# Hybrid transformer layer with delta-rule heads, sparse softmax attention and gated MLP

A Trainium2 kernel in Tile, and a series of changes to it. Each change is traced through the code, then its result is given.

The kernel runs one layer over 1024 tokens: projections, four delta-rule heads, four pairs of softmax heads with near and strided far keys, an output projection and a gated MLP. Large products split each operand into a high and a low part and add three matmuls in PSUM. The work is written as Python generators that `Weave` interleaves by an estimate of time, and every matmul and transpose that `mm` and `tp` issue carries an issue-order token, so the PE follows the order of the code. Tiles come from pools whose tags have fixed slot counts, and intermediate results are parked in DRAM tiles. Data dependencies get generated semaphores, and `after` adds ordering edges where the schedule needs them.

## The inputs

The reference program's inputs, by name, type and shape:

~~~text
x: float32 [1, 1024, 1024]
norm1_w: float32 [1, 1024]
w_in: float32 [1, 1024, 3592]
conv_qkv_w: float32 [1, 4, 1536]
a_log: float32 [1, 4]
dt_bias: float32 [1, 4]
gdn_norm_w: float32 [1, 128]
w_out: float32 [1, 1024, 1024]
norm2_w: float32 [1, 1024]
w_up: float32 [1, 1024, 5632]
ffn_conv_w: float32 [1, 3, 5632]
w_down: float32 [1, 2816, 1024]
final_norm_w: float32 [1024]
~~~

## The kernel

This version passes the check below. Parts that the changes do not touch are left out, as marked.

~~~python
import numpy as np
from contextlib import ExitStack
import concourse.bass as bass
import concourse.tile as tile
from concourse import mybir
F32 = mybir.dt.float32
F32R = mybir.dt.float32r
AF = mybir.ActivationFunctionType
OP = mybir.AluOpType
AX = mybir.AxisListType
PSUM = bass.MemoryType.PSUM
DRAM = bass.MemoryType.DRAM
P = 128
S = 1024
KT = 8
H = 4
NCH = 8
FT = 22
NEG = -1.0e30
APART = 0.5
KSLACK = 1.0
EPS = 1e-6
SLOTS = {"kT": 2, "kU": 2, "dv": 2, "dw": 2, "kt": 4, "uy": 5, "qa": 4, "ev": 2, "go": 2, "Xa": 7, "Xb": 9}
TURNS = {"kT*": ("kT", "kU"), "dv*": ("dv", "dw"), "X": ("Xa",) * 7 + ("Xb",) * 9}
HTAGS = ("kU", "kU", "dw", "dw", "kt", "kt", "kt", "kt", "uy", "uy", "uy", "uy", "uy", "qa", "qa", "qa", "qa",
# ... lines 26 to 28 left out
PTAGS = ("Xb",) * 9 + ("Xa",) * 2
TOKEN = "pe"
SLACK = 3.0
HOP = 0.5
ASLACK = 1.2
MSLACK = 1.5
PSLACK = 0.5
TSLACK = -1.0, -1.1
SSLACK = -1.0
URGENT = 400
VISITS = ((("a0",),), (("a1", "b0"),), (("a2", "b1"), ("c0",)), (("a3", "b2"), ("c1", "d0")),
          (("b3",), ("c2", "d1")), (("c3", "d2"),), (("d3",),))
VISITS = [[[(s[0], int(s[1])) for s in run] for run in visit] for visit in VISITS]
DENSE = ([("k", 3), ("V", 0), ("V", 1)] + [(c, h) for h in range(4) for c in "qv"]
# ... lines 43 to 53 left out
    def add(self, level, gen):
        self.streams.append([self.pe, level, len(self.streams), gen])
    def slot(self, tile, tag, bufs):
        ring = self.rings.setdefault(tag, [])
        name = tile.tensor.name
        self.ready[name] = self.used.get(ring[-bufs], 0.0) if len(ring) >= bufs else 0.0
        ring.append(name)
        return tile
    def slot_free(self, tag, bufs):
        ring = self.rings.get(tag, [])
        return self.used.get(ring[-bufs], 0.0) - self.pe if len(ring) >= bufs else 0.0
# ... lines 65 to 73 left out
    def product(self, us, out, *ins):
        names = [a.tensor.name for a in ins] + [out.tensor.name]
        self.pe = max([self.pe] + [self.ready.get(n, 0.0) for n in names]) + us
        for n in names:
            self.used[n] = max(self.used.get(n, 0.0), self.pe + 0.25)
        self.made[out.tensor.name] = self.pe + 0.25
    def need(self, *tiles, slack=0.0):
        return max([0.0] + [self.ready.get(t.tensor.name, 0.0) for t in tiles]) - self.pe + slack
    def until(self, name):
        while name not in self.done:
            yield 0.3
# ... lines 85 to 101 left out
class Engine:
    def __init__(self, wv, eng, name, fixed, per, lag=0.28, first=None):
        self.args = wv, eng, name, fixed, per, lag, first
    def __getattr__(self, op):
        wv, eng, name, fixed, per, lag, first = self.args
        def call(*a, **kw):
# ... lines 108 to 113 left out
            wv.account(name, us, aps[:1] + acc, aps[1:], lag)
            if first is None:
                return getattr(eng, op)(*a, **kw)
            with first(offset=URGENT):
                return getattr(eng, op)(*a, **kw)
        return call
def hybrid_layer(tc, I, out):
    nc = tc.nc
    wv = Weave()
    ve = Engine(wv, nc.vector, "vector", 0.07, 0.00105)
    ac = Engine(wv, nc.scalar, "scalar", 0.12, 0.00085)
    uv = Engine(wv, nc.vector, "vector", 0.07, 0.00105, first=tc.high_priority)
    ua = Engine(wv, nc.scalar, "scalar", 0.12, 0.00085, first=tc.high_priority)
    po_ = Engine(wv, nc.gpsimd, "gpsimd", 0.15, 0.0021)
    sy = Engine(wv, nc.sync, "sync", 0.05, 0.00142, 2.2)
    sa = Engine(wv, nc.scalar, "actq", 0.05, 0.00142, 2.2)
    es = ExitStack()
    cp = es.enter_context(tc.tile_pool(name="cp", bufs=1))
    wp = es.enter_context(tc.tile_pool(name="wp", bufs=1))
    lp = es.enter_context(tc.tile_pool(name="lp", bufs=1))
    sp = es.enter_context(tc.tile_pool(name="sp", bufs=1))
    pp_ = es.enter_context(tc.tile_pool(name="pp", bufs=2, space=PSUM))
    dp = es.enter_context(tc.tile_pool(name="dp", bufs=1, space=DRAM))
    def tile_(pool, shape, dt, name, tag, bufs):
        return wv.slot(pool.tile(list(shape), dt, name=name, tag=tag, bufs=bufs), tag, bufs)
    turns = {}
    def A(name, tag, dt=F32, shape=(P, 1024)):
        if tag in TURNS:
            i = turns[tag] = turns.get(tag, -1) + 1
            tag = TURNS[tag][i % len(TURNS[tag])]
        return tile_(lp, shape, dt, name, tag, SLOTS[tag])
    def X(name, dt=F32R):
        return A(name, "X", dt)
    def const(name, shape, src=None):
        t = cp.tile(list(shape), F32, name=name)
        if src is not None:
            sy.dma_start(t, src)
        return t
    order = mybir.DependencyInfo(mybir.DependencyClass.NoSync, mybir.DependencyReason.DATA)
    def after(inst, anchor, reason="keeps a slot free until it is needed"):
        tc.add_manual_dep(inst.ins, anchor.ins.name, order, reason=reason)
    def mm(dst, lhs, rhs, us, start=True, stop=True, **kw):
        tc.stamp_issue_order_token(nc.tensor.matmul(dst, lhs, rhs, start=start, stop=stop, **kw).ins, TOKEN)
        wv.product(us, dst, lhs, rhs)
    def tp(dst, src, idt=None, us=0.11):
        tc.stamp_issue_order_token(nc.tensor.transpose(dst, src, ident if idt is None else idt).ins, TOKEN)
        wv.product(us, dst, src)
    def mm3(dst, lhs, rhs, first, last, **kw):
        us = 0.2135 * rhs[0].shape[-1] / 512
        mm(dst, lhs[0], rhs[0], us, first, False, **kw)
        mm(dst, lhs[0], rhs[1], us, False, False, **kw)
        mm(dst, lhs[1], rhs[0], us, False, last, **kw)
    last = {}
    def split(src, hi, lo):
        last["whi"] = ac.activation(hi, src, AF.Copy)
        return ve.tensor_tensor(lo, src, hi.bitcast(F32), op=OP.subtract)
    def raw_weight(src, n=1024):
        st = tile_(wp, [P, n], F32, "wst", "wst", 2)
        sy.dma_start(st, src)
        return st
    def weight(src, n=1024, st=None, spare=False):
        if st is None:
            st = raw_weight(src, n)
# ... lines 177 to 193 left out
    def wk(src, st=None):
        return [t.rearrange("p (k m) -> p k m", k=KT) for t in weight(src, st=st)]
    n1 = const("n1", [P, KT])
    sa.dma_start(n1, I["n1"])
    mhalf = const("mhalf", [P, NCH])
    ve.memset(mhalf, -0.5)
    phalf = const("phalf", [P, NCH])
    ve.memset(phalf, 0.5)
    def rsqrt(dst, src, n):
        po_.tensor_tensor(dst, src, mhalf[:, :n], op=OP.pow)
    mixer = dp.tile([8, P, S], F32, name="mixer")
    mdram = dp.tile([H, 32, 1024], F32, name="mdram")
    gdram = dp.tile([NCH * H, P], F32, name="gdram")
    xdram = dp.tile([H, 32, 1024], F32, name="xdram")
    xtdram = dp.tile([H, 32, 1024], F32, name="xtdram")
    apark = dp.tile([4, 2, P, S], F32, name="apark")
    vpark = dp.tile([S, 512], F32, name="vpark")
    qpark = dp.tile([H, P, S], F32, name="qpark")
    atpark = dp.tile([H, P, S], F32, name="atpark")
    xpark = dp.tile([KT, P, S], F32, name="xpark")
    upark = dp.tile([FT, P, S], F32, name="upark")
    def bank(tag, name="ps"):
        return tile_(pp_, (P, 512), F32, name, tag, 2)
    def next_bank(tag, *tiles, slack=0.0):
        while max(wv.need(*tiles), wv.slot_free(tag, 2)) + slack > 1e-3:
            yield max(wv.need(*tiles), wv.slot_free(tag, 2)) + slack
        return bank(tag)
    def half(i):
        return slice(i * 512, i * 512 + 512)
    def v8(t):
        return t.rearrange("p (c t) -> p c t", c=NCH)
    warm = tile_(sp, [P, P], F32, "warm", "r1", 1)
    ve.memset(warm, 1.0)
    xs, xts = [], []
    acc = A("acc", "go")
    wk0 = []
    def split_x(xt, k, sl):
        hi, lo = xs[k]
        if k == 0:
            mid = sl.start + 256
            ve.tensor_scalar(hi[:, mid:sl.stop], xt[:, mid:sl.stop], n1[:, k:k + 1], None, op0=OP.mult)
            inst = ua.activation(hi[:, sl.start:mid], xt[:, sl.start:mid], AF.Copy, scale=n1[:, k:k + 1])
        else:
            inst = ua.activation(hi[:, sl], xt[:, sl], AF.Copy, scale=n1[:, k:k + 1])
        if k == 0:
            after(inst, his[0] if sl.start else whis[0], "in the order of arrival")
        if k == 1:
            after(inst, whis[1], "the weights come first")
        his[k:] = [inst]
        lo_of[0] = uv.scalar_tensor_tensor(lo[:, sl], xt[:, sl], n1[:, k:k + 1], hi[:, sl].bitcast(F32), op0=OP.mult,
                                           op1=OP.subtract)
    def split_first(src, hi, lo):
        whis.append(ua.activation(hi, src, AF.Copy))
        if len(whis) == 3:
            after(whis[2], his[1], "in the order of arrival")
        return uv.tensor_tensor(lo, src, hi.bitcast(F32), op=OP.subtract)
    his, los, lo_of, sqs, whis = [], [], [None], [], []
    def square(k, hi, lo):
        sq = A("sq", "qa")
        late = "the products wait for the splits first"
        after(ac.activation(sq, xts[k], AF.Square), hi, late)
# ... lines 255 to 358 left out
    beta = sp.tile([P, NCH, H], F32, name="beta")
    gc = sp.tile([P, NCH, H], F32, name="gc")
    ngam = sp.tile([P, NCH, H], F32, name="ngam")
    ngc = sp.tile([P, NCH, H], F32, name="ngc")
    def gates():
# ... lines 364 to 378 left out
        ba = sp.tile([P, NCH, 8], F32, name="ba")
# ... lines 380 to 384 left out
        zt = sp.tile([P, NCH, H], F32, name="zt")
        ve.tensor_tensor(zt, ba[:, :, H:], dtb[:, None, :].to_broadcast([P, NCH, H]), op=OP.add)
        az = sp.tile([P, NCH, H], F32, name="az")
# ... lines 388 to 391 left out
        ea = sp.tile([P, H], F32, name="ea")
        ac.activation(ea, alog, AF.Exp)
        g = sp.tile([P, NCH, H], F32, name="g")
# ... lines 395 to 407 left out
        wv.done.add("gates")
    def scaled(pair, name, by_class=False, tag="ev", t=None, hs=(0, 1)):
        if t is None:
            t = A(name, tag)
# ... lines 412 to 421 left out
    kends = {}
    def conv_silu(xr, j, name, tag):
        y = A(name, tag)
        ac.activation(y, xr, AF.Copy, scale=gcw[:, j, 3:4])
# ... lines 426 to 436 left out
        return y
    def silu2(xr, name):
        y = A(name, "ev")
        ac.activation(y, xr, AF.Tanh, scale=0.5)
        ve.scalar_tensor_tensor(y, y, 1.0, xr, op0=OP.add, op1=OP.mult)
        return y
    def small(name, bufs=2):
        return tile_(sp, (P, NCH), F32, name, name, bufs)
    G = [dict() for _ in range(H)]
    T = {}
    gated = {}
    def first_keys():
        xr = [scaled(pst[2 * h:2 * h + 2], "xr", tag=("ev", "ev", "qa")[h]) for h in range(3)]
        for h in range(3):
            T["k", h] = conv_silu(xr[h], 4 + h, "kT", "kT*")
            wv.add(3, kprep(h))
            yield wv.need(T["k", h])
    def dense():
# ... lines 455 to 468 left out
        def take():
            w = nxt.pop()
            i = place[0] = place[0] + 1
            if i < len(srcs):
                nxt.append(weight(None, st=raw.pop(), spare=i >= 17))
            if i + 1 < len(srcs):
                raw.append(raw_weight(srcs[i + 1]))
            return w
# ... lines 477 to 494 left out
        for i, col in enumerate(DENSE):
# ... lines 496 to 503 left out
            for hh in range(2):
                pt = bank("hf")
                yield wv.need(pt, *w)
                for k in range(KT):
                    mm3(pt, [t[:, k, :] for t in w], [t[:, half(hh)] for t in xs[k]], k == 0, k == KT - 1)
                    yield 0.0
                pair.append(pt)
                if hh == 0:
                    xr = A("aqkv" if kind == "a" else "xr", "go" if kind == "k" else "ev")
                scaled(pair, "xr", kind == "a", t=xr, hs=(hh,))
            if kind == "k":
                T["k", h] = conv_silu(xr, 4 + h, "kT", "kT*")
                wv.add(3, kprep(h))
            elif kind == "q":
                q = conv_silu(xr, h, "qT", "qa")
                wv.add(4, qprep(h, q))
            elif kind == "v":
                v = conv_silu(xr, 8 + h, "vT", "qa")
                wv.add(4, vprep(h, v))
            elif kind == "z":
                og = gated[h] = A("og", "kT*")
                sy.dma_start(og, mixer[h])
                ve.tensor_tensor(og, og, silu2(xr, "zz"), op=OP.mult)
            else:
                sy.dma_start(apark[h, col[2]], xr)
                wv.done.add(col)
        wv.done.add("dense")
    def tokens(src, dst, scale=None, ss=None):
        for hh in range(2):
            pt = yield from next_bank("atr", src)
            for c in range(4):
                i = 4 * hh + c
                tp(pt[:, c * P:(c + 1) * P], src[:, i * P:(i + 1) * P])
            if dst is not None and scale is None:
                ua.activation(dst[:, half(hh)], pt, AF.Copy)
            for c in range(4):
                i = 4 * hh + c
                if scale is not None:
                    ua.activation(dst[:, i * P:(i + 1) * P], pt[:, c * P:(c + 1) * P], AF.Copy,
                                         scale=scale[:, i:i + 1])
                if ss is not None:
                    sq = tile_(sp, [P, P], F32, "sq", ("osq", "w2", "w3", "r2", "r3", "w1", "r1", "w0")[i], 1)
                    ua.activation(sq, pt[:, c * P:(c + 1) * P], AF.Square, accum_out=ss[:, i:i + 1])
        return dst
    def kprep(h):
        d = G[h]
        kT = T["k", h]
        yield from wv.until("gates")
        yield wv.need(gc)
        dec = A("dec", ("dv", "dw")[h % 2])
        gend = small("gend")
        gel = small("gel")
        rows = gdram.rearrange("(c h) t -> h c t", h=H)[h]
        sy.dma_start(v8(dec), bass.AP(tensor=rows.tensor, offset=rows.offset, ap=[[0, P]] + list(rows.ap)))
        po_.affine_select(v8(dec), v8(dec), pattern=[[0, NCH], [1, P]], compare_op=OP.is_ge, fill=NEG,
                                base=0, channel_multiplier=-1)
        late = "the rows may come later than the keys"
        after(ve.tensor_copy(gel, v8(dec)[:, :, P - 1]), kends[h][1], late)
        def decays():
            for c in range(NCH):
                inst = ac.activation(v8(dec)[:, c, :], v8(dec)[:, c, :], AF.Exp, bias=ngc[:, c, h:h + 1])
                after(inst, kends[h][0], late)
                if h:
                    after(inst, last["whi"], "products wait for the weights first")
        if h == 0:
            decays()
        ve.tensor_tensor(gend, gel, gc[:, :, h], op=OP.subtract)
        eg = small("eg")
        ac.activation(eg, gend, AF.Exp)
        ge = small("ge", 4)
        ac.activation(ge, gel, AF.Exp)
        yield wv.need(kT, slack=SLACK + 1.5 * (h == 0))
        ssk = small("ssk")
        d["ktok"] = yield from tokens(kT, A("ktok", "kt"), None, ssk)
        if h:
            decays()
        ve.tensor_scalar(ssk, ssk, 4.0 * EPS, None, op0=OP.add)
        nk = small("nk", 4)
        po_.tensor_tensor(nk, ssk, phalf, op=OP.pow)
        bp = small("bp", 4)
        ve.reciprocal(bp, ssk)
        ve.tensor_tensor(bp, bp, beta[:, :, h], op=OP.mult)
        ke = small("ke", 4)
        ve.tensor_tensor(ke, bp, eg, op=OP.mult)
        um = A("um", "uy", shape=(P, NCH, P))
        for c0 in range(0, NCH, 4):
            pt = yield from next_bank("atr", slack=KSLACK * (c0 == h == 0))
            for c in range(4):
                cs = slice((c0 + c) * P, (c0 + c + 1) * P)
                mm(pt[:, c * P:(c + 1) * P], kT[:, cs], kT[:, cs], 0.215)
            for c in range(4):
                i = c0 + c
                ve.scalar_tensor_tensor(um[:, i, :], pt[:, c * P:(c + 1) * P], bp[:, i:i + 1],
                                               dec[:, i * P:(i + 1) * P], op0=OP.mult, op1=OP.mult)
        md = mdram[h].rearrange("(c r) (j i) -> r j c i", r=4, j=32)
        for r in range(4):
            b = slice(32 * r, 32 * r + 32)
            sy.dma_start(md[r], um[b, :, b])
        d.update(kT=kT, dec=dec, ge=ge, nk=nk, bp=bp, ke=ke, um=um)
        wv.done.add(("k", h))
        if all(("k", i) in wv.done for i in range(H)):
            forward_sub()
# ... lines 606 to 630 left out
    def vprep(h, vT):
        yield from wv.until(("q", h))
        yield wv.need(vT, slack=SLACK)
        G[h]["vtok"] = yield from tokens(vT, A("vtok", ("dv", "dw")[h % 2]), G[h]["nk"])
        wv.done.add(("v", h))
# ... lines 636 to 677 left out
        def v3(b, n):
            return b[:, :NCH * n].rearrange("p (c j) -> p c j", c=NCH)
        def step_a(h, c, o):
            for a, b in halves:
                mm(o[b, c, :], yts[h][a, c, b], x64[h][a, c, 0:32], 0.016)
        def step_b(h, c, o):
            for a, b in halves:
                mm(o[a, c, :], w1[h][b, c, :], yts[h][b, c, b], 0.016)
            b = halves[0][1]
            mm(o[b, c, :], yts[h][b, c, b], w1[h][b, c, :], 0.016)
        def step_c(h, c, o):
            mm(o[up, c, :], yts[h][lo, c, up], x64[h][lo, c, :], 0.076)
        def step_d(h, c, o):
            mm(o[lo, c, :], w2[h][up, c, :], yts[h][up, c, up], 0.076)
        def move_a(h, o):
            w = w1[h] = tile_(sp, [P, NCH, 32], F32, "w1", "t2", 2)
            ac.activation(w[halves[0][1]], o[halves[0][1]], AF.Copy)
            ve.tensor_copy(w[halves[1][1]], o[halves[1][1]])
        def move_b(h, o):
            for a, b in halves:
                ac.activation(yts[h][a, :, b], o[a], AF.Copy, scale=-1.0)
            ve.tensor_scalar(x64[h][32:64, :, 0:32], o[32:64], -1.0, None, op0=OP.mult)
        def move_c(h, o):
            w = w2[h] = tile_(sp, [P, NCH, 64], F32, "w2", "t2", 2)
            ac.activation(w[up], o[up], AF.Copy)
        def move_d(h, o):
            ve.tensor_scalar(yts[h][lo, :, up], o[lo], -1.0, None, op0=OP.mult)
            G[h]["yt"] = yts[h]
            wv.done.add(("m", h))
# ... lines 707 to 723 left out
    def chain_load(h, s):
        t = A("qat", "go" if s == 1 and h < 2 else "qa", shape=(P, 2, 512))
        sy.dma_start(t[:, 0, :], qpark[h][:, half(s)])
        sy.dma_start(t[:, 1, :], atpark[h][:, half(s)])
        return t
    ct = []
    def chain(h):
# ... lines 731 to 743 left out
        for c in range(NCH):
# ... lines 745 to 768 left out
            if c < NCH - 1:
# ... lines 770 to 772 left out
                if c == 0:
                    uv.tensor_copy(sn, ps[:, 2 * P:3 * P])
                else:
                    uv.scalar_tensor_tensor(sn, st, ge[:, c:c + 1], ps[:, 2 * P:3 * P], op0=OP.mult, op1=OP.add)
            yield wv.need(w, qa, slack=HOP)
            po = yield from next_bank("atr")
            if c:
                mm(po[:, P:2 * P], qT, st, 0.215)
            mm(po[:, :P], at, w, 0.215)
            ua.activation(vtok[:, cs], po[:, :P], AF.Copy, scale=rq[:, c:c + 1])
            if c:
                uv.scalar_tensor_tensor(vtok[:, cs], po[:, P:2 * P], gq[:, c:c + 1], vtok[:, cs], op0=OP.mult,
                                        op1=OP.add)
            if c < NCH - 1:
                st = sn
            if c % 4 == 3:
                osq = tile_(sp, [P, 4, P], F32, "osq", "t2", 2)
                hs = half(c // 4)
                ac.activation(osq.rearrange("p c d -> p (c d)"), vtok[:, hs], AF.Square)
                ve.tensor_reduce(out=ms[:, c - 3:c + 1], in_=osq, op=OP.add, axis=AX.X)
            wv.done.add(("c", h, c))
        ve.tensor_scalar(ms, ms, 1.0 / 128, EPS, op0=OP.mult, op1=OP.add)
        rsqrt(ms, ms, NCH)
        po_.tensor_tensor(v8(vtok), v8(vtok), ms[:, :, None].to_broadcast([P, NCH, P]), op=OP.mult)
        wv.add(1, finish(h, vtok))
    def finish(h, osb):
        for hh in range(2):
            pt = yield from next_bank("atr", osb)
            for c in range(4):
                i = 4 * hh + c
                tp(pt[:, c * P:(c + 1) * P], osb[:, i * P:(i + 1) * P])
            ot = tile_(sp, [P, 512], F32, "ot", "t2", 2)
            ac.activation(ot, pt, AF.Copy, scale=gw2)
            sy.dma_start(mixer[h][:, half(hh)], ot)
        wv.done.add(("o", h))
    def by_block(t):
        return t.rearrange("p (n c u) -> p n c u", n=NCH, c=4)
    def att_load(pi):
        qT, kT = [A(nm, "uy") for nm in ("qT", "kT")]
        for i, t in enumerate((qT, kT)):
            sy.dma_start(t, apark[pi, i])
        vn, vc = A("vn", "kt"), A("vc", "kt")
        cols = slice(pi * P, (pi + 1) * P)
        by_class = vpark.rearrange("(n u c) d -> c u n d", n=NCH, c=4)
        for c in range(4):
            sy.dma_start(v8(vn)[32 * c:32 * c + 32], by_class[c][:, :, cols])
        rows = vpark.rearrange("(b p c) d -> b p c d", b=2, c=4)
        for b in range(2):
            sy.dma_start(vc.rearrange("p (b c d) -> p b c d", b=2, c=4)[:, b], rows[b][:, :, cols])
        return qT, kT, vn, vc
    HALVES = (slice(0, 64), slice(64, 128))
    def attention():
        for h in range(2):
            yield from wv.until(("c", h, NCH - 1))
        mk = A("mk", "go", shape=(P, 448))
        sy.dma_start(mk, I["mk"])
        for h in range(H):
            yield from wv.until(("o", h))
        for g in range(2):
            yield from wv.until(("V", g))
        yield from wv.until(("a", 0, 1))
        cur = att_load(0)
        def scores(pair, slack):
            for it, tag in zip(pair, ("asc", "atr")):
                n = it["n"]
                it["k0"] = max(n - 1, 0) * P
                it["near"] = (n + 1) * P - it["k0"]
                it["far"] = max(n - 1, 0) * 32
                it["wd"] = it["far"] + it["near"]
                it["ps"] = [bank(tag) for _ in range(2)]
            yield wv.need(*pair[0]["ps"], slack=slack)
            yield wv.need(pair[0]["q"], pair[0]["k"])
            for it in pair:
                n, k0, far, wd = it["n"], it["k0"], it["far"], it["wd"]
                for e, er in enumerate(HALVES):
                    mm(it["ps"][e][:, far:wd], it["q"][er, n * P:(n + 1) * P], it["k"][er, k0:k0 + wd - far],
                       0.00085 * (wd - far))
            for it in pair:
                n, far = it["n"], it["far"]
                for c in range(4 if far else 0):
                    o = slice(32 * c, 32 * c + 32)
                    for e, er in enumerate(HALVES):
                        mm(it["ps"][e][o, :far].rearrange("p (n u) -> p n u", u=32),
                           it["q"][er, n * P + 32 * c:n * P + 32 * c + 32], by_block(it["k"])[er, :far // 32, c, :],
                           0.00022 * far, tile_position=(64 * e, 32 * c))
                softmax(it)
        def softmax(it):
            pss, wd = it.pop("ps"), it["wd"]
            sm = it["sm"] = A("sm", "dv*", shape=(P, 2, 512))
            mx = tile_(sp, [P, 4], F32, "mx", "mx", 4)
            mn, den = mx[:, :2], mx[:, 2:]
            for e in range(2):
                uv.tensor_tensor_reduce(out=sm[:, e, :wd], in0=pss[e][:, :wd], in1=mk[:, 448 - wd:], scale=-0.125,
                                        scalar=-NEG, op0=OP.add, op1=OP.min, accum_out=mn[:, e:e + 1])
            for e in range(2):
                ua.activation(sm[:, e, :wd], sm[:, e, :wd], AF.Exp, bias=mn[:, e:e + 1], scale=-1.0,
                              accum_out=den[:, e:e + 1])
            it["den"] = den
        def ready_to_turn(pair):
            return max(wv.need(it["sm"], slack=t) for it, t in zip(pair, TSLACK))
        def turn(pair):
            pts = A("pt", "dv*", shape=(P, 2, 2, 256))
            for b, (it, tag) in enumerate(zip(pair, ("asc", "atr"))):
                sm, near, far, u, den = it["sm"], it["near"], it["far"], it["u"], it["den"]
                nn, nf = near // P, -(-far // P)
                pt = it["pt"] = pts[:, b]
                pps = [bank(tag) for _ in range(2)]
                pvs = [pp.rearrange("p (e i t) -> p e i t", e=2, t=64) for pp in pps]
                for e in range(2):
                    for i in range(nn + nf):
                        o = far + i * P if i < nn else (i - nn) * P
                        for pv, rr in zip(pvs, HALVES):
                            tp(pv[:, e, i, :], sm[rr, e, o:o + P], ident[rr, rr], 0.055)
                copies = uv.tensor_copy, lambda dst, src: ua.activation(dst, src, AF.Copy)
                for pv, rr, copy in zip(pvs, HALVES, copies):
                    copy(pt.rearrange("p e (i t) -> p e i t", t=P)[:, :, :nn, rr], pv[:, :, :nn, :])
                    for i in range(nf):
                        rows = min(it["far"] - i * P, P)
                        copy(it["pb"][i][:rows, :, u, rr], pv[:rows, :, nn + i, :])
                rd = it["rd"] = tile_(sp, [P, P], F32, "rd", ("r0", "r1", "w0", "w1")[u], 1)
                uv.reciprocal(den, den)
                po_.tensor_copy(rd.rearrange("p (e d) -> p e d", e=2), den[:, :, None].to_broadcast([P, 2, 64]))
        def spread(pair):
            g = pair[0]["g"]
            yield wv.need(g["rb"], *[it["rd"] for it in pair])
            for it in pair:
                tp(g["rb"][:, it["u"] * P:(it["u"] + 1) * P], it["rd"])
            if pair[1]["u"] == 3:
                g["rT"] = tile_(sp, [P, 512], F32, "rT", "t2", 2)
                ac.activation(g["rT"], g["rb"], AF.Copy)
        def values(pair):
            po = pair[0]["g"]["po"]
            yield wv.need(po, pair[0]["pt"], slack=-PSLACK)
            for it in pair:
                u = it["u"]
                for i in range(it["near"] // P):
                    for e, er in enumerate(HALVES):
                        mm(po[er, u * P:(u + 1) * P], v8(it["vn"])[:, it["k0"] // P + i, er],
                           it["pt"][:, e, i * P:(i + 1) * P], 0.11, u == 0 and i == 0, False, skip_group_check=True)
        def merge_classes(g):
            vcv = g["vc"].rearrange("p (b c d) -> p b c d", b=2, c=4)
            po, hh = g["po"], g["hh"]
            yield wv.need(*g["pb"], slack=-PSLACK)
            parts = (((0, 128, 0), (1, 64, 2)) if hh else ((0, 64, 2),))
            for b, rows, u in parts:
                for c in range(4):
                    for e, er in enumerate(HALVES):
                        mm(po[er].rearrange("p (u t) -> p u t", u=4)[:, u:, 32 * c:32 * c + 32],
                           vcv[:rows, b, c, er], g["pb"][b][:rows, e, u:, 32 * c:32 * c + 32], 0.11 - 0.028 * u,
                           False, c == 3 and b == hh, skip_group_check=True)
        def give(g):
            po, hh = g["po"], g["hh"]
            oT = tile_(sp, [P, 512], F32, "oT", "t2", 2)
            by = [t.rearrange("p (n c u) -> p n c u", n=4, c=4) for t in (po, g["rT"])]
            ve.tensor_tensor(oT.rearrange("p (n u c) -> p n c u", n=4, c=4), *by, op=OP.mult)
            if g["pi"] < 3 or hh == 0:
                sy.dma_start(mixer[4 + g["pi"]][:, half(hh)], oT)
            else:
                last["oT"] = oT
            if hh == 1:
                wv.done.add(("o", 4 + g["pi"]))
        pipe = [None, None]
        def advance(pair):
            older, newer = pipe
            if newer is not None:
                yield ready_to_turn(newer)
            if older is not None:
                g = older[0]["g"]
                if older[0]["u"] == 0:
                    g.update(po=bank("ch"), rb=bank("ch"))
                yield from spread(older)
            if newer is not None:
                turn(newer)
            if older is not None:
                yield from values(older)
                if older[1]["u"] == 3:
                    yield from merge_classes(g)
                    give(g)
            if pair is not None:
                yield from scores(pair, 0.3 if older is None else SSLACK)
            pipe[:] = newer, pair
        for pi in range(4):
            q, k, vn, vc = cur
            for hh in range(2):
                if hh == 1 and pi < 3:
                    yield from wv.until(("a", pi + 1, 1))
                    cur = att_load(pi + 1)
                pb = [A("pb", "qa", shape=(P, 2, 4, P)) for _ in range(1 + hh)]
                if pi == 3 and hh == 1:
                    wv.done.add("last group")
                for rows, b in (((slice(96, 128), 0), (slice(32, 64), 1)) if hh else ((slice(32, 64), 0),)):
                    po_.memset(pb[b][rows, :, 0 if b < hh else 2, :], 0.0)
                g = dict(pb=pb, hh=hh, pi=pi, vc=vc)
                for u in (0, 2):
                    yield from advance([dict(n=4 * hh + i, u=i, q=q, k=k, vn=vn, pb=pb, g=g)
                                        for i in (u, u + 1)])
        for _ in range(2):
            yield from advance(None)
        wv.done.add("attention")
    ots = {}
    x1 = {}
    MORDER = (0, 4, 1, 5, 2, 6, 3, 7)
    def load_residual(m):
        x1[m] = A("x1", "kT")
        sy.dma_start(x1[m], I["xT"][m * P:(m + 1) * P, :])
# ... lines 978 to 1041 left out
    B = {n: [None] * 4 for n in ("B11", "B21", "B22", "T1", "T2", "T3", "T4")}
    hcount = [0]
    def block(name, tag):
        t = A(name, tag, F32R, (P, 2, 512))
        return t[:, 0, :], t[:, 1, :]
    def hblock(name, i):
        b = B[name][i] = block(name, HTAGS[hcount[0]])
        hcount[0] += 1
        return b
    def split_block(b, src):
        return [ac.activation(b[0], src, AF.Copy),
                ve.tensor_tensor(b[1], src, b[0].bitcast(F32), op=OP.subtract)]
    def residual(m):
# ... lines 1055 to 1074 left out
        for h in range(2):
            sl = half(h)
            sq = tile_(sp, [P, 512], F32, "sq2", "t2", 2)
            ac.activation(rstdB[:, sl] if m == 0 else sq, x1[m][:, sl], AF.Square)
            if m:
                ve.tensor_tensor(rstdB[:, sl], rstdB[:, sl], sq, op=OP.add)
    def rms2_power():
        ps = bank("atr")
        for c in range(NCH):
            mm(ps[:, c:c + 1], rstdB[:, c * P:(c + 1) * P], ones[:, :1], 0.215)
        rs = sp.tile([P, NCH], F32, name="rs")
        uv.tensor_scalar(rs, ps[:, :NCH], 1.0 / 1024, EPS, op0=OP.mult, op1=OP.add)
        rsqrt(rs, rs, NCH)
        return rs
    def rms2_spread(rs):
        for h in range(2):
            pb = bank("atr")
            for c in range(4):
                tp(pb[:, c * P:(c + 1) * P], rs[:, 4 * h + c:4 * h + c + 1].to_broadcast([P, P]))
            ve.tensor_copy(rstdB[:, half(h)], pb)
    W = {}
    raws = {}
    def load_up(n):
        raws[n] = []
        for gu in range(2):
            t = tile_(wp, [P, 1024], F32, "wst", "wst" if gu == 0 or n == 0 else "whi", 2)
            sy.dma_start(t, I["wu"][n, gu])
            raws[n].append(t)
    def up_weights(n, names):
        g, u = raws[n]
        w = W.setdefault(n, {})
        g0, g1, u0, u1 = g[:, :512], g[:, 512:], u[:, :512], u[:, 512:]
        made = []
        def combine(dst, a, b, op):
            made.append(ve.tensor_tensor(dst, a, b, op=op))
        if "A11" in names:
            if n == 0:
# ... lines 1112 to 1137 left out
    def up_first():
        load_up(0)
        up_weights(0, ("A11", "S1"))
    PRODUCTS = {"P1": ("A11", "B11"), "P2": ("A12", "B21"), "P3": ("S4", "B22"), "P4": ("A22", "T4"),
                "P5": ("S1", "T1"), "P6": ("S2", "T2"), "P7": ("S3", "T3")}
    def up_product(n, name, pt, first=True, last=True, ks=range(4)):
        wn, hn = PRODUCTS[name]
        w = W[n][wn]
        for k in ks:
            yield wv.need(pt, w[0], w[1], *B[hn][k][:2])
            mm3(pt, [t[:, k * P:(k + 1) * P] for t in w[:2]], B[hn][k][:2], first and k == 0, last and k == 3,
                skip_group_check=True)
    def up(n, before):
        xg, xu = A("xg", "kT"), A("xu", "kT")
        pa = bank("asc", "pa")
        yield from up_product(n, "P1", pa, True, False)
        p1 = tile_(sp, [P, 512], F32, "p1", "t2", 2)
        ac.activation(p1, pa, AF.Copy)
        if before is not None:
            yield from before()
        pc = bank("ch", "pc")
        if before is None:
            yield from up_product(n, "P5", pc, True, False)
            pd = bank("hf", "pd")
            yield from up_product(n, "P2", pd, ks=range(3))
        yield from up_product(n, "P6", pa, False, False)
        u2 = tile_(wp, [P, 512], F32, "u2", "wlo", 2)
        last["u2"] = ac.activation(u2, pa, AF.Copy)
        if before is None:
            yield from up_product(n, "P2", pd, False, ks=(3,))
            rs = rms2_power()
        else:
            yield from up_product(n, "P5", pc, True, False)
        yield from up_product(n, "P7", pa, False, False)
        if before is None:
            rms2_spread(rs)
        else:
            pd = yield from next_bank("hf")
            yield from up_product(n, "P2", pd)
        u3 = tile_(sp, [P, 512], F32, "u3", "t2", 2)
        last["u3"] = ac.activation(u3, pa, AF.Copy)
        ve.tensor_tensor(xu[:, half(1)], u3, pc, op=OP.add)
        ve.tensor_tensor(xg[:, half(0)], p1, pd, op=OP.add)
        yield from up_product(n, "P4", pa, False, True)
        ac.activation(xu[:, half(0)], pa, AF.Copy)
        def rest():
            yield from up_product(n, "P3", pc, False)
            ve.tensor_tensor(xg[:, half(1)], u2, pc, op=OP.add)
            del W[n]
            up_tail(n, xg, xu)
        ve.tensor_tensor(xu, xu, rstdB, op=OP.mult)
        last["rest"] = rest
    def up_tail(n, xg, xu):
        ys = []
# ... lines 1192 to 1205 left out
    UORDER = ("A11", "S1", "S2", "S3", "A12", "S4", "A22")
# ... lines 1207 to 1221 left out
    HT = FT // 2
# ... lines 1223 to 1226 left out
    LAST = 5
    wcount = [0]
    def wd_tile(name="wd"):
        wcount[0] += 1
        return tile_(wp, [P, 2, 512], F32, name, ("wst", "whi", "wlo")[wcount[0] % 3], 2)
    def raw_tile(src):
        t = wd_tile()
        sy.dma_start(t, src)
        return t
    def wd_rows(j, mg):
        v = I["wd"].rearrange("(e j p) c -> j p e c", e=2, p=P)
        return v[j, :, :, mg * 512:mg * 512 + 512]
    def acts(name, tag, j, hh):
        t = A(name, tag, shape=(P, 2, 512))
        sy.dma_start(t, upark.rearrange("(e j) p t -> j p e t", e=2)[j, :, :, half(hh)])
        return t
# ... lines 1243 to 1251 left out
    def split_one(src, tag=None):
        if tag is None:
            tag = PTAGS[pcount[0] % len(PTAGS)]
            pcount[0] += 1
        t = A("pr", tag, F32R, (P, 2, 512))
        b = t[:, 0, :], t[:, 1, :]
        lows.append(split_block(b, src)[1])
        return b
    highs, lows, added = [], [], []
    def behind(inst, n):
        after(inst, added[n], "the banks of the stage are added first")
    def prep(stage, j):
# ... lines 1264 to 1308 left out
    def load_x1(mg, hh):
        for m in range(4 * mg, 4 * mg + 4):
            if not hh:
                x1h[m] = A("x1h", ("kT", "kT", "dv", "dv", "Xa", "Xa", "Xa", "Xa")[m])
            sy.dma_start(x1h[m][:, half(hh)], xpark[m][:, half(hh)])
    def down(pd, i, op, sl, first, last_):
        (whi, wlo), (hhi, hlo) = op
        c = slice(i * P, (i + 1) * P)
        mm3(pd[:, sl], (whi[:, c], wlo[:, c]), (hhi[:, sl], hlo[:, sl]), first, last_, skip_group_check=True)
    def part(m, hh, sl):
        return slice(512 * hh + sl.start, 512 * hh + sl.stop)
    def add_to(pd, m, hh, sl):
        x = x1h[m][:, part(m, hh, sl)]
        added.append(ve.tensor_tensor(x, x, pd[:, sl], op=OP.add))
        return added[-1]
    def complete(m, hh, sl, apart=False):
        sp_ = part(m, hh, sl)
        x = x1h[m][:, sp_]
        sq = tile_(sp, [P, 512], F32, "sq3", "t2", 2)
        if apart:
            ve.tensor_tensor(sq[:, sl], x, x, op=OP.mult)
            return sq
        ac.activation(sq[:, sl] if m else rstdB[:, sp_], x, AF.Square)
        if m:
            ve.tensor_tensor(rstdB[:, sp_], rstdB[:, sp_], sq[:, sl], op=OP.add)
    def mean_of(hh, sl, tag, more=None):
        n_ = (sl.stop - sl.start) // P
        ss = bank(tag)
        for src, o in ((rstdB, 512 * hh + sl.start), (more, sl.start)):
            if src is not None:
                for c in range(n_):
                    mm(ss[:, c:c + 1], src[:, o + c * P:o + c * P + P], ones[:, :1], 0.215,
                       src is rstdB and (c == 0 or more is None), src is more or more is None, skip_group_check=True)
        rs = tile_(sp, [P, 4], F32, "rs3", "rs3", 2)
        uv.tensor_scalar(rs[:, :n_], ss[:, :n_], 1.0 / 1024, EPS, op0=OP.mult, op1=OP.add)
        rsqrt(rs[:, :n_], rs[:, :n_], n_)
        return rs
    def turned(rs, sl, tag):
        pb = bank(tag)
        for c in range((sl.stop - sl.start) // P):
            tp(pb[:, c * P:(c + 1) * P], rs[:, c:c + 1].to_broadcast([P, P]))
        return pb
    def scale_out(hh, sl, pb, ms=range(8), queues=(sy,), anchor=None):
        for m in ms:
            x = x1h[m][:, part(m, hh, sl)]
            inst = ve.scalar_tensor_tensor(x, x, fw[:, m:m + 1], pb[:, :sl.stop - sl.start], op0=OP.mult, op1=OP.mult)
            if anchor is not None:
                after(inst, anchor, "the sums of the last banks go first")
            queues[m % len(queues)].dma_start(out[m * P:(m + 1) * P, part(m, hh, sl)], x)
    def final_norm(hh, sl, tags, between=None):
        rs = mean_of(hh, sl, tags[0])
        if between is not None:
            between()
        scale_out(hh, sl, turned(rs, sl, tags[1]))
    STEPS = [(s_, j) for s_ in range(4) for j in range(HT)]
    XLOADS = {6: (0, 0), 12: (1, 0), 14: (0, 1), 16: (1, 1)}
    ADDS = (((0, 0), (0, 0)), ((0, 1), (1, 1)), ((1, 1), (0, 1)))
# ... lines 1366 to 1394 left out
        def last_product(i, sl):
            for j in range(HT - LAST, HT):
                down(pa[i], i, ops[3, j][0], sl, False, j == HT - 1)
            total = add_to(pa[i], 4 + i, 0, sl)
            return total, complete(4 + i, 0, sl, sl.start > 0 and i == 3)
# ... lines 1400 to 1430 left out
    def tile_of(c):
        return w[:, c:c + 128].reshape(8, 128, 128).transpose(1, 0, 2).reshape(128, 1024)
# ... lines 1433 to 1465 left out
def kernel(**inputs):
# ... lines 1467 to 1470 left out
    I = {n: nc.dram_tensor(f"in_{n}", a.shape, mybir.dt.from_np(a.dtype), kind="ExternalInput").ap()
         for n, a in arrays.items()}
    out = nc.dram_tensor("out_xT", (1024, S), F32, kind="ExternalOutput").ap()
# ... lines 1474 to 1478 left out
~~~

## The check

Each version is built for the chip and then run in the instruction-level simulator with its race detector on. The run must end, and the outputs must be finite and agree with the reference within bounds. A version can fail by a data race (a PSUM bank conflict among them), a semaphore race, a deadlock, NaN or inf, wrong values, a read of memory that it has not written, or a refusal by the build. The simulator fills memory that was never written with NaN and refuses most reads of bytes that still belong to an earlier tile. Tile gives a tile its slot at its first write; tiles of one tag take their slots in the order in which the code first writes them, while other ready work may be reordered; a deadlock over slots is found when the kernel is built.

## Change 1, to the kernel above

~~~diff
--- before.py
+++ after.py
@@ -210,6 +210,7 @@
     vpark = dp.tile([S, 512], F32, name="vpark")
     qpark = dp.tile([H, P, S], F32, name="qpark")
     atpark = dp.tile([H, P, S], F32, name="atpark")
+    ddram = dp.tile([7, 8, P], F32, name="ddram")
     xpark = dp.tile([KT, P, S], F32, name="xpark")
     upark = dp.tile([FT, P, S], F32, name="upark")
     def bank(tag, name="ps"):
@@ -229,12 +230,7 @@
     wk0 = []
     def split_x(xt, k, sl):
         hi, lo = xs[k]
-        if k == 0:
-            mid = sl.start + 256
-            ve.tensor_scalar(hi[:, mid:sl.stop], xt[:, mid:sl.stop], n1[:, k:k + 1], None, op0=OP.mult)
-            inst = ua.activation(hi[:, sl.start:mid], xt[:, sl.start:mid], AF.Copy, scale=n1[:, k:k + 1])
-        else:
-            inst = ua.activation(hi[:, sl], xt[:, sl], AF.Copy, scale=n1[:, k:k + 1])
+        inst = ua.activation(hi[:, sl], xt[:, sl], AF.Copy, scale=n1[:, k:k + 1])
         if k == 0:
             after(inst, his[0] if sl.start else whis[0], "in the order of arrival")
         if k == 1:
@@ -785,11 +781,8 @@
                                         op1=OP.add)
             if c < NCH - 1:
                 st = sn
-            if c % 4 == 3:
-                osq = tile_(sp, [P, 4, P], F32, "osq", "t2", 2)
-                hs = half(c // 4)
-                ac.activation(osq.rearrange("p c d -> p (c d)"), vtok[:, hs], AF.Square)
-                ve.tensor_reduce(out=ms[:, c - 3:c + 1], in_=osq, op=OP.add, axis=AX.X)
+            osq = tile_(sp, [P, P], F32, "osq", "osq", 1)
+            ua.activation(osq, vtok[:, cs], AF.Square, accum_out=ms[:, c:c + 1])
             wv.done.add(("c", h, c))
         ve.tensor_scalar(ms, ms, 1.0 / 128, EPS, op0=OP.mult, op1=OP.add)
         rsqrt(ms, ms, NCH)
@@ -826,6 +819,9 @@
             yield from wv.until(("c", h, NCH - 1))
         mk = A("mk", "go", shape=(P, 448))
         sy.dma_start(mk, I["mk"])
+        dns = [tile_(sp, [P, 32], F32, "dn", f"dn{i}", 1) for i in range(2)]
+        for t in dns:
+            po_.memset(t, 1.0)
         for h in range(H):
             yield from wv.until(("o", h))
         for g in range(2):
@@ -892,8 +888,22 @@
                 rd = it["rd"] = tile_(sp, [P, P], F32, "rd", ("r0", "r1", "w0", "w1")[u], 1)
                 uv.reciprocal(den, den)
                 po_.tensor_copy(rd.rearrange("p (e d) -> p e d", e=2), den[:, :, None].to_broadcast([P, 2, 64]))
+            g = pair[0]["g"]
+            if g["n"] < 7 and pair[1]["u"] == 3:
+                dt = tile_(sp, [P, 32], F32, "dt", "dt", 2)
+                ve.transpose(dt, dns[g["n"] % 2])
+                to = ddram[g["n"]]
+                for b in range(4):
+                    sy.dma_start(to[:, 32 * b:32 * b + 32], dt[32 * b:32 * b + 8, :])
+                rT = g["rT"] = tile_(sp, [P, 512], F32, "rT", "t2", 2)
+                for e, er in enumerate(HALVES):
+                    src = to.rearrange("(u e) t -> e u t", e=2)[e]
+                    sy.dma_start(rT[er].rearrange("p (u t) -> p u t", u=4),
+                                 bass.AP(tensor=src.tensor, offset=src.offset, ap=[[0, 64]] + list(src.ap)))
         def spread(pair):
             g = pair[0]["g"]
+            if g["n"] < 7:
+                return
             yield wv.need(g["rb"], *[it["rd"] for it in pair])
             for it in pair:
                 tp(g["rb"][:, it["u"] * P:(it["u"] + 1) * P], it["rd"])
@@ -939,7 +949,9 @@
             if older is not None:
                 g = older[0]["g"]
                 if older[0]["u"] == 0:
-                    g.update(po=bank("ch"), rb=bank("ch"))
+                    g.update(po=bank("ch"))
+                    if g["n"] == 7:
+                        g.update(rb=bank("ch"))
                 yield from spread(older)
             if newer is not None:
                 turn(newer)
@@ -962,7 +974,7 @@
                     wv.done.add("last group")
                 for rows, b in (((slice(96, 128), 0), (slice(32, 64), 1)) if hh else ((slice(32, 64), 0),)):
                     po_.memset(pb[b][rows, :, 0 if b < hh else 2, :], 0.0)
-                g = dict(pb=pb, hh=hh, pi=pi, vc=vc)
+                g = dict(pb=pb, hh=hh, pi=pi, vc=vc, n=2 * pi + hh)
                 for u in (0, 2):
                     yield from advance([dict(n=4 * hh + i, u=i, q=q, k=k, vn=vn, pb=pb, g=g)
                                         for i in (u, u + 1)])
@@ -1325,10 +1337,9 @@
         sp_ = part(m, hh, sl)
         x = x1h[m][:, sp_]
         sq = tile_(sp, [P, 512], F32, "sq3", "t2", 2)
+        ac.activation(sq[:, sl] if m else rstdB[:, sp_], x, AF.Square)
         if apart:
-            ve.tensor_tensor(sq[:, sl], x, x, op=OP.mult)
             return sq
-        ac.activation(sq[:, sl] if m else rstdB[:, sp_], x, AF.Square)
         if m:
             ve.tensor_tensor(rstdB[:, sp_], rstdB[:, sp_], sq[:, sl], op=OP.add)
     def mean_of(hh, sl, tag, more=None):
~~~

For seven attention groups `rT` now comes from `dns` through `ve.transpose` and `ddram` rather than through PE transposes, and part of a split, one square and the chain's sums of squares move to the scalar engine. Two things are to be checked: whether `dns` holds the reciprocals of `den` for all four `u` when `ve.transpose` reads it, and whether `rT` can take and keep its "t2" slot until `give` has read it.

`dns` is two [P, 32] tiles, filled by `po_.memset(t, 1.0)`. They are local to `attention`, and the only other line that names them is `ve.transpose(dt, dns[g["n"] % 2])`. In `turn`, `uv.reciprocal(den, den)` works in place and `po_.tensor_copy` spreads the result into `rd`. The transpose therefore reads 1.0 in every column, for all four `u`. The eight rows of `ddram[g["n"]]` are 1.0, and the two broadcast reads fill `rT` with 1.0. The true reciprocals sit in `rd`, but `spread` returns for `g["n"] < 7` ahead of its `tp`.

`rT` takes a "t2" slot at its DMA in `turn`. The next `advance` reaches `give`, which reads it and puts `oT` in the other slot, so two slots suffice and the slot is kept.

`give` then multiplies `po` by 1.0. `den` sums the `Exp` of a row whose largest score gives 1, so it exceeds 1 wherever a query has several keys. Seven of eight groups leave unnormalised and only `pi` 3, `hh` 1 is divided: the output values are wrong.

Verdict: it gives wrong values.

Result: the version gave wrong values.

~~~text
output 0 (1, 1024, 1024): relative error 8.514e-02 (under 2e-2 is asked for); farthest at (0, 467, 139): -1.7489371299743652 for -6.624404430389404
~~~

## Change 2, to the kernel above

~~~diff
--- before.py
+++ after.py
@@ -210,6 +210,7 @@
     vpark = dp.tile([S, 512], F32, name="vpark")
     qpark = dp.tile([H, P, S], F32, name="qpark")
     atpark = dp.tile([H, P, S], F32, name="atpark")
+    ddram = dp.tile([7, 8, P], F32, name="ddram")
     xpark = dp.tile([KT, P, S], F32, name="xpark")
     upark = dp.tile([FT, P, S], F32, name="upark")
     def bank(tag, name="ps"):
@@ -229,12 +230,7 @@
     wk0 = []
     def split_x(xt, k, sl):
         hi, lo = xs[k]
-        if k == 0:
-            mid = sl.start + 256
-            ve.tensor_scalar(hi[:, mid:sl.stop], xt[:, mid:sl.stop], n1[:, k:k + 1], None, op0=OP.mult)
-            inst = ua.activation(hi[:, sl.start:mid], xt[:, sl.start:mid], AF.Copy, scale=n1[:, k:k + 1])
-        else:
-            inst = ua.activation(hi[:, sl], xt[:, sl], AF.Copy, scale=n1[:, k:k + 1])
+        inst = ua.activation(hi[:, sl], xt[:, sl], AF.Copy, scale=n1[:, k:k + 1])
         if k == 0:
             after(inst, his[0] if sl.start else whis[0], "in the order of arrival")
         if k == 1:
@@ -785,11 +781,8 @@
                                         op1=OP.add)
             if c < NCH - 1:
                 st = sn
-            if c % 4 == 3:
-                osq = tile_(sp, [P, 4, P], F32, "osq", "t2", 2)
-                hs = half(c // 4)
-                ac.activation(osq.rearrange("p c d -> p (c d)"), vtok[:, hs], AF.Square)
-                ve.tensor_reduce(out=ms[:, c - 3:c + 1], in_=osq, op=OP.add, axis=AX.X)
+            osq = tile_(sp, [P, P], F32, "osq", "osq", 1)
+            ua.activation(osq, vtok[:, cs], AF.Square, accum_out=ms[:, c:c + 1])
             wv.done.add(("c", h, c))
         ve.tensor_scalar(ms, ms, 1.0 / 128, EPS, op0=OP.mult, op1=OP.add)
         rsqrt(ms, ms, NCH)
@@ -826,6 +819,9 @@
             yield from wv.until(("c", h, NCH - 1))
         mk = A("mk", "go", shape=(P, 448))
         sy.dma_start(mk, I["mk"])
+        dns = [tile_(sp, [P, 32], F32, "dn", f"dn{i}", 1) for i in range(2)]
+        for t in dns:
+            po_.memset(t, 1.0)
         for h in range(H):
             yield from wv.until(("o", h))
         for g in range(2):
@@ -889,11 +885,29 @@
                     for i in range(nf):
                         rows = min(it["far"] - i * P, P)
                         copy(it["pb"][i][:rows, :, u, rr], pv[:rows, :, nn + i, :])
+                g = it["g"]
+                if g["n"] < 7:
+                    uv.reciprocal(dns[g["n"] % 2][:, 2 * u:2 * u + 2], den)
+                    continue
                 rd = it["rd"] = tile_(sp, [P, P], F32, "rd", ("r0", "r1", "w0", "w1")[u], 1)
                 uv.reciprocal(den, den)
                 po_.tensor_copy(rd.rearrange("p (e d) -> p e d", e=2), den[:, :, None].to_broadcast([P, 2, 64]))
+            g = pair[0]["g"]
+            if g["n"] < 7 and pair[1]["u"] == 3:
+                dt = tile_(sp, [P, 32], F32, "dt", "dt", 2)
+                ve.transpose(dt, dns[g["n"] % 2])
+                to = ddram[g["n"]]
+                for b in range(4):
+                    sy.dma_start(to[:, 32 * b:32 * b + 32], dt[32 * b:32 * b + 8, :])
+                rT = g["rT"] = tile_(sp, [P, 512], F32, "rT", "t2", 2)
+                for e, er in enumerate(HALVES):
+                    src = to.rearrange("(u e) t -> e u t", e=2)[e]
+                    sy.dma_start(rT[er].rearrange("p (u t) -> p u t", u=4),
+                                 bass.AP(tensor=src.tensor, offset=src.offset, ap=[[0, 64]] + list(src.ap)))
         def spread(pair):
             g = pair[0]["g"]
+            if g["n"] < 7:
+                return
             yield wv.need(g["rb"], *[it["rd"] for it in pair])
             for it in pair:
                 tp(g["rb"][:, it["u"] * P:(it["u"] + 1) * P], it["rd"])
@@ -939,7 +953,9 @@
             if older is not None:
                 g = older[0]["g"]
                 if older[0]["u"] == 0:
-                    g.update(po=bank("ch"), rb=bank("ch"))
+                    g.update(po=bank("ch"))
+                    if g["n"] == 7:
+                        g.update(rb=bank("ch"))
                 yield from spread(older)
             if newer is not None:
                 turn(newer)
@@ -962,7 +978,7 @@
                     wv.done.add("last group")
                 for rows, b in (((slice(96, 128), 0), (slice(32, 64), 1)) if hh else ((slice(32, 64), 0),)):
                     po_.memset(pb[b][rows, :, 0 if b < hh else 2, :], 0.0)
-                g = dict(pb=pb, hh=hh, pi=pi, vc=vc)
+                g = dict(pb=pb, hh=hh, pi=pi, vc=vc, n=2 * pi + hh)
                 for u in (0, 2):
                     yield from advance([dict(n=4 * hh + i, u=i, q=q, k=k, vn=vn, pb=pb, g=g)
                                         for i in (u, u + 1)])
~~~

For seven attention groups the reciprocals of `den` go into `dns`, then through `ve.transpose` and `ddram` into `rT`; `split_x` and the chain's squares use the scalar engine. Two things are to be checked: whether the `ddram` rows and broadcast reads put each reciprocal at its query and head in `rT`, and whether `rT` can take and keep its "t2" slot until `give` reads it.

`turn` writes 1/`den` of item `u`, head e, to column 2u+e of `dns`, one query per partition; the memset covers the other 24 columns. The transpose follows the pair with `u` 2 and 3, so all eight columns are set. VectorE transposes 32x32 blocks (the Trainium skill, "VectorE: DVE Perf Modes"), so `dt[32b+k, j]` is `dns[32b+j, k]`. Four DMAs put rows 0 to 7 of each block into `ddram` row k, columns 32b to 32b+31. The reads take "(u e) t -> e u t" with step 0 over 64 partitions: `rT[64e+d, 128u+t]` is the reciprocal of query t, head e. `values` puts that query and head at the same place in `po`. `ddram` is a tracked tile, so reads wait for writes.

In `attention`, "t2" is taken in the order `rT`, `oT`, `rT`, `oT`, from two slots. `rT` waits for its slot and for `ddram`; `give` follows in the next `advance`, and the matmuls before it need no "t2" tile. `give` frees `rT`, and the DMA to `mixer` frees `oT`. Both places hold.

Verdict: it passes the check.

Result: the version passed the check.

## Change 3, on top of change 2

~~~diff
--- before.py
+++ after.py
@@ -126,6 +126,7 @@
     ua = Engine(wv, nc.scalar, "scalar", 0.12, 0.00085, first=tc.high_priority)
     po_ = Engine(wv, nc.gpsimd, "gpsimd", 0.15, 0.0021)
     sy = Engine(wv, nc.sync, "sync", 0.05, 0.00142, 2.2)
+    sq = Engine(wv, nc.sync, "small", 0.05, 0.00036, 0.4)
     sa = Engine(wv, nc.scalar, "actq", 0.05, 0.00142, 2.2)
     es = ExitStack()
     cp = es.enter_context(tc.tile_pool(name="cp", bufs=1))
@@ -211,6 +212,8 @@
     qpark = dp.tile([H, P, S], F32, name="qpark")
     atpark = dp.tile([H, P, S], F32, name="atpark")
     ddram = dp.tile([7, 8, P], F32, name="ddram")
+    ndram = dp.tile([S], F32, name="ndram")
+    odram = dp.tile([H, 32, 4 * S], F32, name="odram")
     xpark = dp.tile([KT, P, S], F32, name="xpark")
     upark = dp.tile([FT, P, S], F32, name="upark")
     def bank(tag, name="ps"):
@@ -518,8 +521,10 @@
                 wv.add(4, vprep(h, v))
             elif kind == "z":
                 og = gated[h] = A("og", "kT*")
-                sy.dma_start(og, mixer[h])
-                ve.tensor_tensor(og, og, silu2(xr, "zz"), op=OP.mult)
+                of = odram[h].rearrange("j (c a t) -> a j c t", c=NCH, a=4)
+                for a in range(4):
+                    sq.dma_start(v8(og)[32 * a:32 * a + 32], of[a])
+                ve.scalar_tensor_tensor(og, og, gw2, silu2(xr, "zz"), op0=OP.mult, op1=OP.mult)
             else:
                 sy.dma_start(apark[h, col[2]], xr)
                 wv.done.add(col)
@@ -789,14 +794,14 @@
         po_.tensor_tensor(v8(vtok), v8(vtok), ms[:, :, None].to_broadcast([P, NCH, P]), op=OP.mult)
         wv.add(1, finish(h, vtok))
     def finish(h, osb):
+        yield wv.need(osb)
         for hh in range(2):
-            pt = yield from next_bank("atr", osb)
+            ot = tile_(sp, [P, 512], F32, "ot", "t2", 2)
             for c in range(4):
-                i = 4 * hh + c
-                tp(pt[:, c * P:(c + 1) * P], osb[:, i * P:(i + 1) * P])
-            ot = tile_(sp, [P, 512], F32, "ot", "t2", 2)
-            ac.activation(ot, pt, AF.Copy, scale=gw2)
-            sy.dma_start(mixer[h][:, half(hh)], ot)
+                ve.transpose(ot[:, c * P:c * P + P], osb[:, (4 * hh + c) * P:(4 * hh + c + 1) * P])
+            to = odram[h].rearrange("j (f b i) -> b j f i", f=32, b=4)[:, :, 16 * hh:16 * hh + 16]
+            for b in range(4):
+                sq.dma_start(to[b], ot[32 * b:32 * b + 32].rearrange("p (f i) -> p f i", i=32))
         wv.done.add(("o", h))
     def by_block(t):
         return t.rearrange("p (n c u) -> p n c u", n=NCH, c=4)
@@ -898,11 +903,11 @@
                 ve.transpose(dt, dns[g["n"] % 2])
                 to = ddram[g["n"]]
                 for b in range(4):
-                    sy.dma_start(to[:, 32 * b:32 * b + 32], dt[32 * b:32 * b + 8, :])
+                    sq.dma_start(to[:, 32 * b:32 * b + 32], dt[32 * b:32 * b + 8, :])
                 rT = g["rT"] = tile_(sp, [P, 512], F32, "rT", "t2", 2)
                 for e, er in enumerate(HALVES):
                     src = to.rearrange("(u e) t -> e u t", e=2)[e]
-                    sy.dma_start(rT[er].rearrange("p (u t) -> p u t", u=4),
+                    sq.dma_start(rT[er].rearrange("p (u t) -> p u t", u=4),
                                  bass.AP(tensor=src.tensor, offset=src.offset, ap=[[0, 64]] + list(src.ap)))
         def spread(pair):
             g = pair[0]["g"]
@@ -1098,16 +1103,16 @@
         ps = bank("atr")
         for c in range(NCH):
             mm(ps[:, c:c + 1], rstdB[:, c * P:(c + 1) * P], ones[:, :1], 0.215)
-        rs = sp.tile([P, NCH], F32, name="rs")
-        uv.tensor_scalar(rs, ps[:, :NCH], 1.0 / 1024, EPS, op0=OP.mult, op1=OP.add)
-        rsqrt(rs, rs, NCH)
-        return rs
-    def rms2_spread(rs):
-        for h in range(2):
-            pb = bank("atr")
-            for c in range(4):
-                tp(pb[:, c * P:(c + 1) * P], rs[:, 4 * h + c:4 * h + c + 1].to_broadcast([P, P]))
-            ve.tensor_copy(rstdB[:, half(h)], pb)
+        rs = tile_(sp, [P, 32], F32, "rs", "dt", 2)
+        ve.memset(rs, 1.0)
+        uv.tensor_scalar(rs[:, :NCH], ps[:, :NCH], 1.0 / 1024, EPS, op0=OP.mult, op1=OP.add)
+        rsqrt(rs[:, :NCH], rs[:, :NCH], NCH)
+        dt = tile_(sp, [P, 32], F32, "dt", "dt", 2)
+        uv.transpose(dt, rs)
+        to = ndram.rearrange("(c t) -> c t", c=NCH)
+        for b in range(4):
+            sq.dma_start(to[:, 32 * b:32 * b + 32], dt[32 * b:32 * b + NCH, :])
+        sy.dma_start(rstdB, bass.AP(tensor=ndram.tensor, offset=ndram.offset, ap=[[0, P]] + list(ndram.ap)))
     W = {}
     raws = {}
     def load_up(n):
@@ -1180,13 +1185,12 @@
         u2 = tile_(wp, [P, 512], F32, "u2", "wlo", 2)
         last["u2"] = ac.activation(u2, pa, AF.Copy)
         if before is None:
-            yield from up_product(n, "P2", pd, False, ks=(3,))
-            rs = rms2_power()
+            rms2_power()
         else:
             yield from up_product(n, "P5", pc, True, False)
         yield from up_product(n, "P7", pa, False, False)
         if before is None:
-            rms2_spread(rs)
+            yield from up_product(n, "P2", pd, False, ks=(3,))
         else:
             pd = yield from next_bank("hf")
             yield from up_product(n, "P2", pd)
@@ -1341,10 +1345,9 @@
         sp_ = part(m, hh, sl)
         x = x1h[m][:, sp_]
         sq = tile_(sp, [P, 512], F32, "sq3", "t2", 2)
+        ac.activation(sq[:, sl] if m else rstdB[:, sp_], x, AF.Square)
         if apart:
-            ve.tensor_tensor(sq[:, sl], x, x, op=OP.mult)
             return sq
-        ac.activation(sq[:, sl] if m else rstdB[:, sp_], x, AF.Square)
         if m:
             ve.tensor_tensor(rstdB[:, sp_], rstdB[:, sp_], sq[:, sl], op=OP.add)
     def mean_of(hh, sl, tag, more=None):
~~~

`finish` and the second norm's spread replace PE transposes by `ve.transpose` and trips through `odram` and `ndram`; `gw2` moves to the gate, small transfers to `sq`, and one square to the scalar engine. Two things are to be checked: whether `odram` is read back in the layout `finish` wrote, and whether `rstdB` is reloaded after its sums are read and before products use it.

`ve.transpose` turns 32x32 blocks, so `ot` at row 32b+j, column 32(f-16·hh)+i holds token 32b+i, feature 32a+j of a chunk, with f = 4·chunk + a. `finish` sends it to row j, column 128f + 32b + i of `odram[h]`, sixteen f per half from `16 * hh`. The gate reads "j (c a t) -> a j c t": column 512c + 128a + t is that same column for t = 32b+i. It lands in `og` at partition 32a+j, chunk c, token t, the transposed head. Partitions are features there, so `gw2` applies per partition, once.

Eight matmuls in `rms2_power` read `rstdB` into `ps`. `rs`, `dt`, `ndram` and the new `rstdB` each derive from the one before, so the reload stands behind all eight reads. `ve.memset(rs, 1.0)` covers the 24 spare columns. `ndram[128c+t]` is `rs[t, c]`, broadcast to every partition. `rs` and `dt` fit the two "dt" slots. `ve.tensor_tensor(xu, xu, rstdB, op=OP.mult)` is written later in `up`, so it waits for that DMA. Both places hold.

Verdict: it passes the check.

Result: the version passed the check.

## Change 4, on top of change 3

~~~diff
--- before.py
+++ after.py
@@ -521,10 +521,17 @@
                 wv.add(4, vprep(h, v))
             elif kind == "z":
                 og = gated[h] = A("og", "kT*")
-                of = odram[h].rearrange("j (c a t) -> a j c t", c=NCH, a=4)
-                for a in range(4):
-                    sq.dma_start(v8(og)[32 * a:32 * a + 32], of[a])
-                ve.scalar_tensor_tensor(og, og, gw2, silu2(xr, "zz"), op0=OP.mult, op1=OP.mult)
+                if h > 1:
+                    of = odram[h].rearrange("j (c a t) -> a j c t", c=NCH, a=4)
+                    for a in range(4):
+                        sq.dma_start(v8(og)[32 * a:32 * a + 32], of[a])
+                else:
+                    sy.dma_start(og, mixer[h])
+                zz = silu2(xr, "zz")
+                if h > 1:
+                    ve.scalar_tensor_tensor(og, og, gw2, zz, op0=OP.mult, op1=OP.mult)
+                else:
+                    ve.tensor_tensor(og, og, zz, op=OP.mult)
             else:
                 sy.dma_start(apark[h, col[2]], xr)
                 wv.done.add(col)
@@ -794,14 +801,23 @@
         po_.tensor_tensor(v8(vtok), v8(vtok), ms[:, :, None].to_broadcast([P, NCH, P]), op=OP.mult)
         wv.add(1, finish(h, vtok))
     def finish(h, osb):
-        yield wv.need(osb)
-        for hh in range(2):
+        if h > 1:
+            yield wv.need(osb)
+            for hh in range(2):
+                ot = tile_(sp, [P, 512], F32, "ot", "t2", 2)
+                for c in range(4):
+                    ve.transpose(ot[:, c * P:c * P + P], osb[:, (4 * hh + c) * P:(4 * hh + c + 1) * P])
+                to = odram[h].rearrange("j (f b i) -> b j f i", f=32, b=4)[:, :, 16 * hh:16 * hh + 16]
+                for b in range(4):
+                    sq.dma_start(to[b], ot[32 * b:32 * b + 32].rearrange("p (f i) -> p f i", i=32))
+        for hh in range(2 * (h < 2)):
+            pt = yield from next_bank("atr", osb)
+            for c in range(4):
+                i = 4 * hh + c
+                tp(pt[:, c * P:(c + 1) * P], osb[:, i * P:(i + 1) * P])
             ot = tile_(sp, [P, 512], F32, "ot", "t2", 2)
-            for c in range(4):
-                ve.transpose(ot[:, c * P:c * P + P], osb[:, (4 * hh + c) * P:(4 * hh + c + 1) * P])
-            to = odram[h].rearrange("j (f b i) -> b j f i", f=32, b=4)[:, :, 16 * hh:16 * hh + 16]
-            for b in range(4):
-                sq.dma_start(to[b], ot[32 * b:32 * b + 32].rearrange("p (f i) -> p f i", i=32))
+            ac.activation(ot, pt, AF.Copy, scale=gw2)
+            sy.dma_start(mixer[h][:, half(hh)], ot)
         wv.done.add(("o", h))
     def by_block(t):
         return t.rearrange("p (n c u) -> p n c u", n=NCH, c=4)
@@ -866,8 +882,10 @@
                 uv.tensor_tensor_reduce(out=sm[:, e, :wd], in0=pss[e][:, :wd], in1=mk[:, 448 - wd:], scale=-0.125,
                                         scalar=-NEG, op0=OP.add, op1=OP.min, accum_out=mn[:, e:e + 1])
             for e in range(2):
-                ua.activation(sm[:, e, :wd], sm[:, e, :wd], AF.Exp, bias=mn[:, e:e + 1], scale=-1.0,
-                              accum_out=den[:, e:e + 1])
+                inst = ua.activation(sm[:, e, :wd], sm[:, e, :wd], AF.Exp, bias=mn[:, e:e + 1], scale=-1.0,
+                                     accum_out=den[:, e:e + 1])
+            if it["n"] == 1 and it["g"]["n"] == 0:
+                last["exp"] = inst
             it["den"] = den
         def ready_to_turn(pair):
             return max(wv.need(it["sm"], slack=t) for it, t in zip(pair, TSLACK))
@@ -897,6 +915,7 @@
                 rd = it["rd"] = tile_(sp, [P, P], F32, "rd", ("r0", "r1", "w0", "w1")[u], 1)
                 uv.reciprocal(den, den)
                 po_.tensor_copy(rd.rearrange("p (e d) -> p e d", e=2), den[:, :, None].to_broadcast([P, 2, 64]))
+        def rows_out(pair):
             g = pair[0]["g"]
             if g["n"] < 7 and pair[1]["u"] == 3:
                 dt = tile_(sp, [P, 32], F32, "dt", "dt", 2)
@@ -951,6 +970,7 @@
             if hh == 1:
                 wv.done.add(("o", 4 + g["pi"]))
         pipe = [None, None]
+        ungiven = []
         def advance(pair):
             older, newer = pipe
             if newer is not None:
@@ -964,11 +984,18 @@
                 yield from spread(older)
             if newer is not None:
                 turn(newer)
+            while ungiven:
+                give(ungiven.pop())
+            if newer is not None:
+                rows_out(newer)
             if older is not None:
                 yield from values(older)
                 if older[1]["u"] == 3:
                     yield from merge_classes(g)
-                    give(g)
+                    if g["n"] < 6:
+                        ungiven.append(g)
+                    else:
+                        give(g)
             if pair is not None:
                 yield from scores(pair, 0.3 if older is None else SSLACK)
             pipe[:] = newer, pair
~~~

Heads 0 and 1 return to the PE transpose and `mixer`, while `give` is postponed past the next `turn` for groups below 6 and `rows_out` is split from `turn`. Two things are to be checked: whether `po` and `rT` keep their "ch" and "t2" slots until the postponed `give` without blocking later tiles, and whether each head is read where `finish` wrote it, with `gw2` applied once.

`merge_classes` for group n ends in the `advance` whose `older` has `u` 2 and 3. The next `advance` takes `po` of n+1 from "ch", then runs `turn(newer)`, `give` of n, and `rows_out`. Two `po` fill the two "ch" slots; `po` of n+2 comes two calls later, after `give` of n has freed its bank. On "t2" the order is `rT` n, `oT` n, `rT` n+1: `oT` takes the second slot, and the multiply in `give` frees `rT` n for `rT` n+1, because `rows_out` follows `give`. Group 6 fails `g["n"] < 6` and is given at once, so both banks are free for `po` and `rb` of group 7. No tile waits for a later reader.

For `h` 0 and 1, `range(2 * (h < 2))` gives two halves, scaled by `gw2` into `mixer[h]`; the gate reads `mixer[h]` and multiplies by `zz` alone. For `h` 2 and 3 that range is empty. They write `odram[h]` unscaled at column 128(4c+a)+t, the gate reads 512c+128a+t, and its `scalar_tensor_tensor` applies `gw2`. Each head gets the weight once.

Verdict: it passes the check.

Result: the version passed the check.
